# A change to a kernel

A Trainium2 kernel in Tile for eight cores. Each change is traced through the code before it is run; then its result is given, and at the end why.

## The inputs

From the reference program:

~~~python
D_MODEL = 1024
BATCH = 1
SEQ = 1024
DEPTH = 1
N_ATTN_HEADS = 8
ATTN_HEAD_DIM = 64
ATTN_WIDTH = N_ATTN_HEADS * ATTN_HEAD_DIM
N_REC_HEADS = 4
REC_HEAD_DIM = 128
REC_WIDTH = N_REC_HEADS * REC_HEAD_DIM
D_MIX = ATTN_WIDTH + REC_WIDTH
IN_COLS = 3 * ATTN_WIDTH + N_ATTN_HEADS + 4 * REC_WIDTH
SPLIT_POINTS = (ATTN_WIDTH, 2 * ATTN_WIDTH, 3 * ATTN_WIDTH,
                3 * ATTN_WIDTH + N_ATTN_HEADS,
                3 * ATTN_WIDTH + N_ATTN_HEADS + REC_WIDTH,
                3 * ATTN_WIDTH + N_ATTN_HEADS + 2 * REC_WIDTH,
                3 * ATTN_WIDTH + N_ATTN_HEADS + 3 * REC_WIDTH)
D_FF = 2816
CONV_WIDTH = 3
FOX_BLOCK = 128
HGRN_CHUNK = 64
LN_EPS = 1e-5
RMS_EPS = 1e-6
DEEPNORM_ALPHA = (2.0 * DEPTH) ** 0.25
DEEPNORM_BETA = (8.0 * DEPTH) ** -0.25
kernel_name = 'hybrid_fox_hgrn2_deepnorm'
_drawn_inputs = setup_float32
def setup_float32(seed: int = 0) -> dict:
    key = jax.random.key(0)
    ks = jax.random.split(key, 17)
    def nrm(k, shape, scale):
        return jax.random.normal(k, shape, jnp.float32) * scale
    col_scale = jnp.concatenate([
        jnp.ones((2 * ATTN_WIDTH,), jnp.float32),
        jnp.full((ATTN_WIDTH,), DEEPNORM_BETA, jnp.float32),
        jnp.ones((N_ATTN_HEADS + 2 * REC_WIDTH,), jnp.float32),
        jnp.full((REC_WIDTH,), DEEPNORM_BETA, jnp.float32),
        jnp.ones((REC_WIDTH,), jnp.float32)])
    return {
        'x': nrm(ks[0], (BATCH, SEQ, D_MODEL), 1.0),
        'ln_emb_g': 1.0 + nrm(ks[1], (D_MODEL,), 0.05),
        'ln_emb_b': nrm(ks[2], (D_MODEL,), 0.02),
        'w_in': nrm(ks[3], (DEPTH, D_MODEL, IN_COLS), D_MODEL ** -0.5) * col_scale,
        'fox_f_bias': 1.0 + nrm(ks[4], (DEPTH, N_ATTN_HEADS), 0.1),
        'fox_norm_g': 1.0 + nrm(ks[5], (DEPTH, ATTN_WIDTH), 0.05),
        'hgrn_lower_bounds': nrm(ks[6], (DEPTH, REC_WIDTH), 0.1),
        'hgrn_norm_g': 1.0 + nrm(ks[7], (DEPTH, REC_WIDTH), 0.05),
        'w_o': nrm(ks[8], (DEPTH, D_MIX, D_MODEL), D_MIX ** -0.5 * DEEPNORM_BETA),
        'ln_mix_g': 1.0 + nrm(ks[9], (DEPTH, D_MODEL), 0.05),
        'ln_mix_b': nrm(ks[10], (DEPTH, D_MODEL), 0.02),
        'w_up': nrm(ks[11], (DEPTH, D_MODEL, 2 * D_FF), D_MODEL ** -0.5 * DEEPNORM_BETA),
        'conv_w': nrm(ks[12], (DEPTH, CONV_WIDTH, 2 * D_FF), CONV_WIDTH ** -0.5),
        'conv_b': nrm(ks[13], (DEPTH, 2 * D_FF), 0.02),
        'w_down': nrm(ks[14], (DEPTH, D_FF, D_MODEL), D_FF ** -0.5 * DEEPNORM_BETA),
        'ln_ffn_g': 1.0 + nrm(ks[15], (DEPTH, D_MODEL), 0.05),
        'ln_ffn_b': nrm(ks[16], (DEPTH, D_MODEL), 0.02),
    }
def setup_float32(seed=0):
    import zlib
    import numpy as np
    out = dict(_drawn_inputs(seed))
    spreads = {}
    factors = {'fox_f_bias': 3.291,
     'fox_norm_g': 3.367,
     'hgrn_norm_g': 5.851,
     'ln_mix_b': 2.9,
     'conv_b': 8.0,
     'ln_ffn_b': 2.86}
    for name, (base, spread) in spreads.items():
        noise = np.random.default_rng([zlib.crc32(name.encode()), seed]).standard_normal(out[name].shape)
        drawn = base * np.exp(spread * noise) if base else spread * noise
        out[name] = __import__('jax').numpy.asarray(drawn.astype(out[name].dtype))
    for name, factor in factors.items():
        out[name] = (out[name] * factor).astype(out[name].dtype)
    return out
def setup_inputs():
    return {k: jnp.asarray(v).astype(jnp.bfloat16) for k, v in setup_float32(0).items()}
~~~

## The kernel

This version passes the check below.

~~~python
import numpy as np
import ml_dtypes
from concourse import mybir, bass
from concourse.libnrt import PhysicalAddress, get_dma_mask_from_physical, logical_to_physical_core_id, TRN2_NUM_CORES_PER_NODE
from concourse.kernels.custom_comms.operand import DstId, remote_transfer
AF = mybir.ActivationFunctionType
ALU = mybir.AluOpType
AX = mybir.AxisListType
BF = mybir.dt.bfloat16
F32 = mybir.dt.float32
U8 = mybir.dt.uint8
G = [list(range(8))]
NODE = TRN2_NUM_CORES_PER_NODE
ALPHA = 2.0 ** 0.25
NEG = -1e30
def input_shard_spec():
    return {"x": (None, ("core_a", "core_b", "hbm"), None)}
def _tables():
    bf = ml_dtypes.bfloat16
    p = np.arange(128)
    ident = np.eye(128, dtype=np.float32)
    m_qk = np.where(p[None, :] > p[:, None], NEG, 0.0)
    m_kq = np.where(p[None, :] < p[:, None], NEG, 0.0)
    ones = np.ones((128, 128))
    cbf = np.concatenate([ident, m_qk, m_kq, ones, ones / 128.0, ones / 1024.0], axis=1).astype(bf)
    tri = (p[:, None] <= p[None, :]).astype(np.float32)
    cf = np.concatenate([tri, np.ones((128, 128), np.float32)], axis=1)
    s, t = p[:, None], p[None, :]
    lv = []
    for h in (16, 8):
        lv.append((s // (2 * h) == t // (2 * h)) & (s % (2 * h) < h) & (t % (2 * h) >= h))
    lv.append((s // 8 == t // 8) & (s <= t))
    lmask = np.concatenate(lv, axis=1).astype(np.uint8)
    core = np.zeros((8, 128, 4), np.float32)
    vmask = np.zeros((2, 128, 128), np.uint8)
    vfill = np.zeros((2, 128, 128), np.float32)
    for par in range(2):
        vmask[par][:, par * 64:par * 64 + 64] = 1
        vfill[par][:, (1 - par) * 64] = 1.0
    for r in range(8):
        par = r % 2
        core[r, par * 64:par * 64 + 64, 0] = 1.0
        core[r, par * 64:par * 64 + 64, 1] = 0.125
        core[r, (1 - par) * 64, 1] = 1e-3
        core[r, :, 2] = par
        core[r, :, 3] = 1.0 if r else 0.0
    return cbf, cf, lmask, core, vmask, vfill.astype(bf)
def after(tc, inst, target, sync=True):
    cls = mybir.DependencyClass.Sync if sync else mybir.DependencyClass.NoSync
    tc.add_manual_dep(inst.ins, target.ins.name, mybir.DependencyInfo(cls, mybir.DependencyReason.DATA), reason="order")
def kernel(tc, ins, outs):
    nc = tc.nc
    V, S, T, P, D = nc.vector, nc.scalar, nc.tensor, nc.gpsimd, nc.sync
    x = ins["x"]
    w_in = ins["w_in"][0].rearrange("(k p) c -> p k c", p=128)
    out = outs[0]
    pid = nc.partition_id()
    h2 = pid // 2
    par = pid % 2
    cbf_n, cf_n, lm_n, core_n, vm_n, vf_n = _tables()
    t_cbf = nc.inline_tensor(cbf_n, name="t_cbf")
    t_cf = nc.inline_tensor(cf_n, name="t_cf")
    t_lm = nc.inline_tensor(lm_n, name="t_lm")
    t_core = nc.inline_tensor(core_n, name="t_core")
    t_vm = nc.inline_tensor(vm_n, name="t_vm")
    t_vf = nc.inline_tensor(vf_n, name="t_vf")
    with tc.sbuf_pool(name="pers", bufs=1) as pp:
        wup = pp.tile([128, 8, 5632], BF, name="wup")
        wo = pp.tile([128, 8, 1024], BF, name="wo")
        xn = [pp.tile([128, 8, 4, 128], BF, name=f"xn{i}", tag=f"xn{i}") for i in range(2)]
        xr = pp.tile([128, 8, 132], BF, name="xr")
        cb = pp.tile([128, 768], BF, name="cb")
        cvec = pp.tile([128, 34], F32, name="cvec")
        ctap = pp.tile([128, 176], F32, name="ctap")
        ctab = pp.tile([128, 4], F32, name="ctab")
        epst = pp.tile([128, 4], F32, name="epst")
        ident, mqk, mkq = cb[:, 0:128], cb[:, 128:256], cb[:, 256:384]
        ones_b, ones128, ones1024 = cb[:, 384:512], cb[:, 512:640], cb[:, 640:768]
        V.memset(epst[:, 0:1], 1e-5)
        V.memset(epst[:, 1:2], 1e-6)
        V.memset(epst[:, 2:3], 1e-5 / ALPHA ** 2)
        V.memset(epst[:, 3:4], 1.0)
        S.preload_act_table_set("natural_log_exp_and_others")
        with tc.sbuf_pool(name="ph1", bufs=1) as p1:
            xs = p1.tile([128, 1024], BF, name="xs", tag="probs", bufs=3)
            vr = p1.tile([16, 128], BF, name="vr")
            vr2 = p1.tile([18, 128], BF, name="vr2")
            tr0 = p1.tile([88, 128], BF, name="tr0")
            tr1 = p1.tile([88, 128], BF, name="tr1")
            wqk = p1.tile([128, 8, 128], BF, name="wqk")
            wv = p1.tile([128, 8, 72], BF, name="wv")
            wr = p1.tile([128, 4, 8, 128], BF, name="wr")
            fbb = p1.tile([128, 1], BF, name="fbb")
            fb = p1.tile([128, 1], F32, name="fb")
            cf = p1.tile([128, 256], F32, name="cf")
            lmask = p1.tile([128, 3, 128], U8, name="lmask")
            vaug = p1.tile([128, 8, 128], BF, name="vaug")
            for i in range(2):
                D.dma_start(out=xs[:, i * 512:(i + 1) * 512], in_=x[0][:, i * 512:(i + 1) * 512])
            S.dma_start(out=cb[:, 0:128], in_=t_cbf[:, 0:128])
            S.dma_start(out=vr[0:8, :], in_=ins["ln_emb_g"].rearrange("(k p) -> k p", p=128))
            S.dma_start(out=vr[8:16, :], in_=ins["ln_emb_b"].rearrange("(k p) -> k p", p=128))
            for i, base in ((1, 2056), (0, 1544), (3, 3080)):
                D.dma_start(out=wr[:, i], in_=w_in[:, :, bass.ds(h2 * 128 + base, 128)])
            D.dma_start(out=cb[:, 128:768], in_=t_cbf[:, 128:768])
            D.dma_start(out=ctab[:], in_=t_core[bass.ds(pid, 1)].rearrange("o p c -> (o p) c"))
            xT = [p1.tile([128, 4, 128], BF, name=f"xT{i}") for i in range(2)]
            with tc.psum_pool(name="ps0", bufs=1) as ps0:
                pv = ps0.tile([128, 16], BF, name="pv")
                st = p1.tile([128, 2, 6], F32, name="st")
                mv = p1.tile([128, 2], F32, name="mv")
                rs = p1.tile([128, 1], F32, name="rs")
                xh = p1.tile([128, 1024], BF, name="xh", tag="probs", bufs=3)
                for i in range(2):
                    V.bn_stats(st[:, i, :], xs[:, i * 512:(i + 1) * 512])
                V.bn_aggr(mv[:], st[:])
                S.activation(rs[:], mv[:, 1:2], AF.Ln, bias=epst[:, 0:1])
                rsi = S.activation(rs[:], rs[:], AF.Exp, scale=-0.5)
                sgt = S.preload_act_table_set("sigmoid_and_others")
                after(tc, sgt, rsi, sync=False)
                T.transpose(pv[:], vr[:], ident[0:16, 0:16])
                V.tensor_copy(cvec[:, 0:16], pv[:])
                for hh in range(2):
                    V.tensor_scalar(xh[:, hh * 512:(hh + 1) * 512], xs[:, hh * 512:(hh + 1) * 512], mv[:, 0:1], rs[:], ALU.subtract, ALU.mult)
                    pt = ps0.tile([128, 4, 128], BF, name=f"pt{hh}")
                    for k in range(4):
                        T.transpose(pt[:, k, :], xh[:, (hh * 4 + k) * 128:(hh * 4 + k + 1) * 128], ident)
                    for k in range(4):
                        kk_ = hh * 4 + k
                        if k % 2:
                            gate_act = S.activation(xT[hh][:, k, :], pt[:, k, :], AF.Identity, bias=cvec[:, 8 + kk_:9 + kk_], scale=cvec[:, kk_:kk_ + 1])
                        else:
                            gate_mm = V.tensor_scalar(xT[hh][:, k, :], pt[:, k, :], cvec[:, kk_:kk_ + 1], cvec[:, 8 + kk_:9 + kk_], ALU.mult, ALU.add)
                pwarm = ps0.tile([128, 512], F32, name="pwarm")
                for i in range(11):
                    wm = T.matmul(pwarm[:], lhsT=ident, rhs=xh[:, 0:512], start=True, stop=True)
                    after(tc, wm, gate_act)
            P.memset(vaug[:], 0.0)
            P.memset(vaug[:, :, bass.ds(64 - par * 64, 1)], 1.0)
            gfox = p1.tile([128, 1], F32, name="gfox")
            PT = p1.tile([128, 4, 128], BF, name="PT")
            P.memset(PT[:], 0.0)
            qa = p1.tile([128, 1024], BF, name="qa")
            ka = p1.tile([128, 1024], BF, name="ka")
            P.memset(qa[64:96, :], 0.0)
            P.memset(qa[64:67, :], 1.0)
            P.memset(ka[64:96, :], 0.0)
            P.memset(ka[96:97, :], 1.0)
            rmask = p1.tile([128, 4, 128], F32, name="rmask")
            P.memset(rmask[:], 1.0)
            P.memset(rmask[:, :, 0:1], 0.0)
            def lateload(dst, src):
                after(tc, D.dma_start(out=dst, in_=src), gate_mm)
            lateload(wv[:, :, 0:64], w_in[:, :, bass.ds(pid * 64 + 1024, 64)])
            lateload(wv[:, :, 64:72], w_in[:, :, 1536:1544])
            lateload(fbb[:], ins["fox_f_bias"][:, bass.ds(pid, 1)].partition_broadcast(128).rearrange("p a b -> p (a b)"))
            lateload(wqk[:, :, 0:64], w_in[:, :, bass.ds(pid * 64, 64)])
            lateload(wqk[:, :, 64:128], w_in[:, :, bass.ds(pid * 64 + 512, 64)])
            lateload(cf[:], t_cf[:, :])
            lateload(wr[:, 2], w_in[:, :, bass.ds(h2 * 128 + 2568, 128)])
            lateload(vr2[16:17, :], ins["fox_norm_g"][0].rearrange("(k p) -> k p", p=128)[bass.ds(h2, 1), :])
            lateload(vr2[17:18, :], ins["hgrn_norm_g"][0].rearrange("(k p) -> k p", p=128)[bass.ds(h2, 1), :])
            lateload(vr2[0:8, :], ins["ln_mix_g"][0].rearrange("(k p) -> k p", p=128))
            lateload(vr2[8:16, :], ins["ln_mix_b"][0].rearrange("(k p) -> k p", p=128))
            lateload(lmask[:], t_lm[:, :].rearrange("p (l c) -> p l c", l=3))
            lateload(tr0[:], ins["conv_w"][0, 0:2].rearrange("j (t c) -> (j t) c", c=128))
            lateload(tr1[0:44, :], ins["conv_w"][0, 2].rearrange("(t c) -> t c", c=128))
            lateload(tr1[44:88, :], ins["conv_b"][0].rearrange("(t c) -> t c", c=128))
            with tc.collective(replica_groups=G, shared_outs=[xn[0][:], xn[1][:]], sems=2) as cc:
                for i in range(2):
                    cc.remote_dma_broadcast_einops(xn[i][:], xT[i][:], remote_sem=cc.sems[i], repeat="R p k s -> S p R k s")
                for i in range(2):
                    cc.wait_inc(cc.sems[i], 16, acquire=[xn[i][:]])
            Lf = p1.tile([128, 512], F32, name="Lf")
            vrec = p1.tile([128, 4, 128], BF, name="vrec")
            silq = p1.tile([128, 512], BF, name="silq")
            kk = p1.tile([128, 512], BF, name="kk")
            gate = p1.tile([128, 512], BF, name="gate")
            lf = p1.tile([128, 8], F32, name="lf")
            zf = p1.tile([128, 8], F32, name="zf")
            fsend = p1.tile([128, 8, 132], BF, name="fsend")
            rsend = p1.tile([128, 8, 68], BF, name="rsend")
            rrecv = pp.tile([128, 8, 68], BF, name="rrecv")
            frecv = pp.tile([128, 8, 132], BF, name="frecv")
            with tc.psum_pool(name="psA", bufs=1, reuse_waits="tile") as psA:
                BUFS = {"h": 2, "s1": 2, "s2": 2, "pO": 1, "sm": 1}
                def bank(tag, shape=(128, 512), dt=F32):
                    return psA.tile(list(shape), dt, name="bk_" + tag, tag=tag, bufs=BUFS[tag])
                def half_rows(k):
                    return xn[k // 4][:, bass.ds(par * 4, 4), k % 4, :]
                pr = [bank("h"), bank("h"), bank("s1")]
                pq = [bank("s1"), bank("s2")]
                for kh_ in range(2):
                    for i, wi in enumerate((1, 0, 3)):
                        for k in range(kh_ * 4, kh_ * 4 + 4):
                            T.matmul(pr[i][:].rearrange("p (r s) -> p r s", r=4), lhsT=wr[:, wi, k, :], rhs=half_rows(k), start=k == 0, stop=k == 7)
                e_f = p1.tile([128, 512], F32, name="e_f", tag="e_", bufs=2)
                S.activation(e_f[:], pr[0][:], AF.Exp, scale=-1.0)
                V.tensor_scalar(e_f[:], e_f[:], 4.85e8, None, ALU.min)
                S.activation(Lf[:], e_f[:], AF.Ln, bias=1.0)
                bp = p1.tile([128, 4, 128], F32, name="bp")
                bpf = bp[:].rearrange("p c t -> p (c t)")
                V.tensor_tensor_scan(bpf, rmask[:].rearrange("p c t -> p (c t)"), Lf[:], 0.0, ALU.mult, ALU.add)
                s_f = p1.tile([128, 512], F32, name="s_f", tag="e_", bufs=2)
                S.activation(s_f[:], Lf[:], AF.Exp, scale=-1.0)
                V.tensor_tensor(kk[:], e_f[:], s_f[:], ALU.mult)
                e_q = p1.tile([128, 512], F32, name="e_q", tag="g_", bufs=2)
                S.activation(e_q[:], pr[1][:], AF.Exp, scale=-1.0)
                P.tensor_scalar(e_q[:], e_q[:], 1e18, None, ALU.min)
                S.activation(e_q[:], e_q[:], AF.Ln, bias=1.0)
                S.activation(e_q[:], e_q[:], AF.Exp, scale=-1.0)
                V.tensor_tensor(silq[:], pr[1][:], e_q[:], ALU.mult)
                e_g = p1.tile([128, 512], F32, name="e_g", tag="g_", bufs=2)
                S.activation(e_g[:], pr[2][:], AF.Exp, scale=-1.0)
                P.tensor_scalar(e_g[:], e_g[:], 1e18, None, ALU.min)
                S.activation(e_g[:], e_g[:], AF.Ln, bias=1.0)
                S.activation(e_g[:], e_g[:], AF.Exp, scale=-1.0)
                V.tensor_tensor(gate[:], pr[2][:], e_g[:], ALU.mult)
                V.tensor_copy(fb[:], fbb[:])
                for b in range(2):
                    pv = bank("pO" if b else "sm", (128, 4, 72))
                    for i in range(4):
                        t = b * 4 + i
                        for k in range(8):
                            T.matmul(pv[:, i, :], lhsT=xn[k // 4][:, t, k % 4, :], rhs=wv[:, k, :], start=k == 0, stop=k == 7)
                    V.tensor_scalar(zf[:, b * 4:b * 4 + 4], pv[:, :, bass.ds(pid + 64, 1)].rearrange("p t o -> p (t o)"), fb[:, 0:1], None, ALU.add)
                    V.tensor_copy(vaug[:, b * 4:b * 4 + 4, bass.ds(par * 64, 64)], pv[:, :, 0:64])
                az = p1.tile([128, 8], F32, name="az")
                V.scalar_tensor_tensor(az[:], zf[:], -1.0, zf[:], ALU.mult, ALU.min)
                ei = S.activation(az[:], az[:], AF.Exp)
                S.activation(az[:], az[:], AF.Ln, bias=1.0)
                V.scalar_tensor_tensor(lf[:], zf[:], 0.0, az[:], ALU.min, ALU.subtract)
                lpre = p1.tile([128, 8], F32, name="lpre")
                V.memset(lpre[:, 0:1], 0.0)
                V.tensor_tensor_scan(lpre[:, 1:8], rmask[:, 0, 1:8], lf[:, 0:7], 0.0, ALU.mult, ALU.add)
                pcs = bank("sm", (128, 8))
                T.matmul(pcs[:], lhsT=cf[:, 0:128], rhs=lf[:], start=True, stop=False)
                T.matmul(pcs[:], lhsT=cf[:, 128:256], rhs=lpre[:], start=False, stop=True)
                c3 = p1.tile([128, 8, 3], BF, name="c3")
                cr = p1.tile([128, 8], F32, name="cr")
                V.tensor_scalar(c3[:, :, 0], pcs[:], -1.0, None, ALU.mult)
                V.scalar_tensor_tensor(cr[:], pcs[:], -1.0, c3[:, :, 0], ALU.mult, ALU.subtract)
                V.tensor_copy(c3[:, :, 1], cr[:])
                V.tensor_tensor(c3[:, :, 2], cr[:], c3[:, :, 1], ALU.subtract)
                for b in range(2):
                    pcr = bank("s2")
                    for t in range(4):
                        T.matmul(pcr[0:3, t * 128:(t + 1) * 128], lhsT=c3[:, b * 4 + t, :], rhs=ident, start=True, stop=True)
                    S.copy(ka[64:67, b * 512:(b + 1) * 512], pcr[0:3, :])
                for n in range(2):
                    for k in range(8):
                        T.matmul(pq[n][:].rearrange("p (r s) -> p r s", r=4), lhsT=wqk[:, k, :], rhs=xn[k // 4][:, n * 4:n * 4 + 4, k % 4, :], start=k == 0, stop=k == 7)
                for n in range(2):
                    S.activation(qa[0:64, n * 512:(n + 1) * 512], pq[n][0:64, :], AF.Copy, scale=0.125)
                    S.copy(ka[0:64, n * 512:(n + 1) * 512], pq[n][64:128, :])
                pvr = bank("s2", (128, 4, 128))
                for st_ in range(4):
                    for k in range(8):
                        T.matmul(pvr[:, st_, :], lhsT=xn[k // 4][:, bass.ds(par * 4 + st_, 1), k % 4, :].rearrange("p o s -> p (o s)"), rhs=wr[:, 2, k, :], start=k == 0, stop=k == 7)
                S.copy(vrec[:], pvr[:])
                wu = ins["w_up"][0].rearrange("(k p) c -> p k c", p=128)
                wor = ins["w_o"][0].rearrange("(k p) c -> p k c", p=128)
                stream = []
                def load(dst, src, gate_inst):
                    d = D.dma_start(out=dst, in_=src)
                    if gate_inst is not None:
                        after(tc, d, gate_inst)
                    if len(stream) >= 3:
                        after(tc, d, stream[-3])
                    stream.append(d)
                def load_up(g, gate_inst):
                    for half in range(2):
                        c0 = half * 2816 + g * 256
                        load(wup[:, :, c0:c0 + 256], wu[:, :, c0:c0 + 256], gate_inst)
                for i in range(4):
                    load(wo[:, 2 * i:2 * i + 2, :], wor[:, 2 * i:2 * i + 2, :], gate_mm)
                for g in range(6):
                    load_up(g, gate_mm)
                eb = p1.tile([128, 4, 128], F32, name="eb")
                S.activation(eb[:], bp[:], AF.Exp, scale=-1.0)
                qh = p1.tile([128, 4, 128], BF, name="qh")
                q4 = silq[:].rearrange("p (c t) -> p c t", c=4)
                k4 = kk[:].rearrange("p (c t) -> p c t", c=4)
                kh = p1.tile([128, 4, 128], BF, name="kh")
                d0 = p1.tile([128, 512], F32, name="D", tag="D", bufs=3)
                e0 = p1.tile([128, 512], BF, name="E", tag="E", bufs=3)
                P.tensor_tensor(d0[:].rearrange("p (c t) -> p c t", c=4), bp[:], bp[:, :, 127:128].to_broadcast([128, 4, 128]), ALU.subtract)
                S.activation(e0[:], d0[:], AF.Exp)
                V.tensor_tensor(kh[:], k4, e0[:].rearrange("p (c t) -> p c t", c=4), ALU.mult)
                pkt = bank("h", (128, 4, 128), BF)
                for c in range(4):
                    T.transpose(pkt[:, c, :], kh[:, c, :], ident)
                khT = p1.tile([128, 4, 128], BF, name="khT")
                S.copy(khT[:], pkt[:])
                pU = bank("h", (128, 4, 128))
                for c in range(4):
                    T.matmul(pU[:, c, :], lhsT=khT[:, c, :], rhs=vrec[:, c, :], start=True, stop=True)
                Sf = p1.tile([128, 3, 128], F32, name="Sf")
                Sb = p1.tile([128, 4, 128], BF, name="Sb")
                V.tensor_copy(Sf[:, 0, :], pU[:, 0, :])
                for c in range(1, 4):
                    V.scalar_tensor_tensor(Sf[:, c, :] if c < 3 else Sb[:, 3, :], Sf[:, c - 1, :], eb[:, c, 127:128], pU[:, c, :], ALU.mult, ALU.add)
                P.tensor_copy(Sb[:, 0:3, :], Sf[:])
                P.tensor_tensor(qh[:], q4, eb[:], ALU.mult)
                ep = p1.tile([128, 4], F32, name="ep")
                V.memset(ep[:, 0:1], 1.0)
                for c in range(1, 4):
                    V.tensor_tensor(ep[:, c:c + 1], ep[:, c - 1:c], eb[:, c - 1, 127:128], ALU.mult)
                qf = p1.tile([128, 4, 128], BF, name="qf")
                P.tensor_tensor(qf[:], qh[:], ep[:].unsqueeze(2).to_broadcast([128, 4, 128]), ALU.mult)
                Sall = p1.tile([128, 8, 128], BF, name="Sall")
                Sx = p1.tile([128, 128], BF, name="Sx")
                with tc.collective(replica_groups=G, shared_outs=[Sall[:]], sems=1) as cc:
                    cc.remote_dma_broadcast_einops(Sall[:], Sb[:, 3, :], remote_sem=cc.sems[0], repeat="R p f -> S p R f")
                    cc.wait_inc(cc.sems[0], 16, acquire=[Sall[:]])
                pw = bank("sm", (128, 18), BF)
                T.transpose(pw[:], vr2[:], ident[0:18, 0:18])
                V.tensor_copy(cvec[:, 16:34], pw[:])
                pc = bank("sm", (128, 176), BF)
                T.transpose(pc[:, 0:88], tr0[:], ident[0:88, 0:88])
                T.transpose(pc[:, 88:176], tr1[:], ident[0:88, 0:88])
                V.tensor_copy(ctap[:], pc[:])
                tapv = ctap[:].rearrange("p (j t) -> p j t", j=4)
                V.tensor_scalar(tapv[:, :, 22:44], tapv[:, :, 22:44], 1.0 / ALPHA, None, ALU.mult)
                V.tensor_tensor(gfox[:], cvec[:, 32:33], ctab[:, 0:1], ALU.mult)
                h2p = (pid + 7) // 2
                for sgm in range(2):
                    for hh in range(2):
                        P.tensor_scalar(xr[:, hh * 4:hh * 4 + 4, sgm * 66 + 2:sgm * 66 + 66],
                                        xn[hh][:, bass.ds(h2 + 4 * sgm, 1), :, bass.ds(par * 64, 64)].rearrange("p o k s -> p (o k) s"), ALPHA, None, ALU.mult)
                        hr = h2p if sgm else (h2p + 4) % 8
                        P.tensor_scalar(xr[:, hh * 4:hh * 4 + 4, sgm * 66:sgm * 66 + 2],
                                        xn[hh][:, bass.ds(hr, 1), :, bass.ds(126 - par * 64, 2)].rearrange("p o k s -> p (o k) s"), ALPHA, None, ALU.mult)
                def level(li):
                    h = (64, 32, 16, 8)[li]
                    nb = 512 // (2 * h)
                    Dd = p1.tile([128, 512], F32, name="D", tag="D", bufs=3)
                    Ee = p1.tile([128, 512], BF, name="E", tag="E", bufs=3)
                    dv = Dd[:].rearrange("p (b t) -> p b t", b=nb)
                    ev = Ee[:].rearrange("p (b t) -> p b t", b=nb)
                    bv = bpf.rearrange("p (b t) -> p b t", b=nb)
                    eng = P
                    eng.tensor_tensor(dv, bv, bv[:, :, h - 1:h].to_broadcast([128, nb, 2 * h]), ALU.subtract)
                    S.activation(ev[:, :, 0:h], dv[:, :, 0:h], AF.Exp)
                    S.activation(ev[:, :, h:2 * h], dv[:, :, h:2 * h], AF.Exp, scale=-1.0)
                    M = p1.tile([128, 512], BF, name="M", tag="M", bufs=3)
                    mvw = M[:].rearrange("p (b t) -> p b t", b=nb)
                    V.tensor_tensor(mvw[:, :, 0:h], ev[:, :, 0:h], kk[:].rearrange("p (b t) -> p b t", b=nb)[:, :, 0:h], ALU.mult)
                    V.tensor_tensor(mvw[:, :, h:2 * h], ev[:, :, h:2 * h], silq[:].rearrange("p (b t) -> p b t", b=nb)[:, :, h:2 * h], ALU.mult)
                    pl = bank("h", (128, 4, 128))
                    for c in range(4):
                        T.matmul(pl[:, c, :], lhsT=M[:, c * 128:(c + 1) * 128], rhs=M[:, c * 128:(c + 1) * 128], start=True, stop=True)
                    if h == 64:
                        S.copy(PT[0:64, :, 64:128], pl[0:64, :, 64:128])
                    elif h == 32:
                        S.copy(PT[0:32, :, 32:64], pl[0:32, :, 32:64])
                        S.copy(PT[64:96, :, 96:128], pl[64:96, :, 96:128])
                    else:
                        V.copy_predicated(PT[:], lmask[:, li - 2, :].unsqueeze(1).to_broadcast([128, 4, 128]), pl[:])
                def diag8():
                    b8 = bpf.rearrange("p (b t) -> p b t", b=64)
                    Dd = p1.tile([128, 512], F32, name="D", tag="D", bufs=3)
                    Eq = p1.tile([128, 512], BF, name="E", tag="E", bufs=3)
                    Ek = p1.tile([128, 512], BF, name="E", tag="E", bufs=3)
                    Qd = p1.tile([128, 512], BF, name="Qd", tag="M", bufs=3)
                    Kd = p1.tile([128, 512], BF, name="Kd", tag="M", bufs=3)
                    P.tensor_tensor(Dd[:].rearrange("p (b t) -> p b t", b=64), b8, b8[:, :, 3:4].to_broadcast([128, 64, 8]), ALU.subtract)
                    S.activation(Eq[:], Dd[:], AF.Exp, scale=-1.0)
                    S.activation(Ek[:], Dd[:], AF.Exp)
                    V.tensor_tensor(Qd[:], Eq[:], silq[:], ALU.mult)
                    V.tensor_tensor(Kd[:], Ek[:], kk[:], ALU.mult)
                    pl = bank("h", (128, 4, 128))
                    for c in range(4):
                        T.matmul(pl[:, c, :], lhsT=Kd[:, c * 128:(c + 1) * 128], rhs=Qd[:, c * 128:(c + 1) * 128], start=True, stop=True)
                    V.copy_predicated(PT[:], lmask[:, 2, :].unsqueeze(1).to_broadcast([128, 4, 128]), pl[:])
                mx = p1.tile([128, 8, 2], F32, name="mx")
                mb = p1.tile([128, 8], BF, name="mb")
                def fox_max(i):
                    w = (i + 1) * 128
                    nch = 1 if w <= 512 else 2
                    for c in range(nch):
                        n0, n1 = c * 512, min(w, c * 512 + 512)
                        pS = bank("s1")
                        dg = n1 == w
                        T.matmul(pS[:, 0:n1 - n0], lhsT=qa[0:96, i * 128:w], rhs=ka[0:96, n0:n1], start=True, stop=not dg)
                        if dg:
                            T.matmul(pS[:, i * 128 - n0:w - n0], lhsT=ident, rhs=mqk, start=False, stop=True)
                        V.tensor_reduce(mx[:, i, c:c + 1], pS[:, 0:n1 - n0], AX.X, ALU.max)
                    V.tensor_reduce(mb[:, i:i + 1], mx[:, i, 0:nch], AX.X, ALU.max, negate=True)
                    pm = bank("sm", (128, 128))
                    T.matmul(pm[0:1, :], lhsT=mb[:, i:i + 1], rhs=ident, start=True, stop=True)
                    S.copy(qa[96:97, i * 128:w], pm[0:1, :])
                pO = {}
                def fox_out(i):
                    pr_ = p1.tile([128, 8, 128], BF, name="probs", tag="probs", bufs=3)
                    qsl = slice(i * 128, (i + 1) * 128)
                    for c in range(0, i + 1, 4):
                        pS = bank("s2", (128, 4, 128))
                        js = range(c, min(c + 4, i + 1))
                        for j in js:
                            lastj = j == js[-1]
                            if j == i:
                                T.matmul(pS[:, j - c, :], lhsT=ident, rhs=mkq, start=j == c, stop=False, skip_group_check=True)
                            T.matmul(pS[:, j - c, :], lhsT=ka[0:97, j * 128:(j + 1) * 128], rhs=qa[0:97, qsl], start=j == c and j != i, stop=lastj, skip_group_check=True)
                        S.activation(pr_[:, c:js[-1] + 1, :], pS[:, 0:len(js), :], AF.Exp)
                    if i % 4 == 0:
                        pO[i // 4] = bank("pO")
                    for j in range(i + 1):
                        T.matmul(pO[i // 4][:, (i % 4) * 128:(i % 4) * 128 + 128], lhsT=vaug[:, j, :], rhs=pr_[:, j, :], start=i % 4 == 0 and j == 0, stop=i % 4 == 3 and j == i, skip_group_check=True)
                def fox_norm(n):
                    sqf = p1.tile([128, 512], BF, name="sqf", bufs=1)
                    rf = p1.tile([128, 512], F32, name="rf", tag="g_", bufs=2)
                    S.activation(sqf[:], pO[n][:], AF.Square, scale=ctab[:, 1:2])
                    pss = bank("s2")
                    T.matmul(pss[:], lhsT=ones_b, rhs=sqf[:], start=True, stop=True)
                    og = p1.tile([128, 512], BF, name="og", tag="og", bufs=1)
                    rfb = p1.tile([128, 512], BF, name="rfb", tag="rfb", bufs=1)
                    S.activation(og[:], pO[n][:], AF.Copy, scale=gfox[:, 0:1])
                    S.activation(rf[:], pss[:], AF.Ln)
                    S.activation(rfb[:], rf[:], AF.Exp, scale=-0.5)
                    V.tensor_tensor(fsend[:, :, n * 66 + 2:n * 66 + 66], og[:].rearrange("p (s r) -> p s r", s=8),
                                    rfb[:].rearrange("p (s r) -> p s r", s=8), ALU.mult)
                def rec_out():
                    po = bank("h", (128, 4, 128))
                    for c in range(4):
                        T.matmul(po[:, c, :], lhsT=vrec[:, c, :], rhs=PT[:, c, :], start=c == 0, stop=False, skip_group_check=True)
                        if c:
                            T.matmul(po[:, c, :], lhsT=Sb[:, c - 1, :], rhs=qh[:, c, :], start=False, stop=False, skip_group_check=True)
                    V.tensor_scalar(Sx[:], Sall[:, bass.ds(h2 * 2, 1), :].rearrange("p o f -> p (o f)"), ctab[:, 2:3], None, ALU.mult)
                    pof = po[:].rearrange("p c t -> p (c t)")
                    T.matmul(pof, lhsT=Sx[:], rhs=qf[:].rearrange("p c t -> p (c t)"), start=False, stop=True, skip_group_check=True)
                    sq = p1.tile([128, 512], BF, name="sq")
                    S.activation(sq[:], pof, AF.Square)
                    pss = bank("h")
                    T.matmul(pss[:], lhsT=ones128, rhs=sq[:], start=True, stop=True)
                    rr = p1.tile([128, 512], F32, name="rr", tag="e_", bufs=2)
                    rrb = p1.tile([128, 512], BF, name="rrb")
                    S.activation(rr[:], pss[:], AF.Ln, bias=epst[:, 1:2])
                    S.activation(rrb[:], rr[:], AF.Exp, scale=-0.5)
                    V.scalar_tensor_tensor(rrb[:], gate[:], cvec[:, 33:34], rrb[:], ALU.mult, ALU.mult)
                    V.tensor_tensor(rsend[:, :, 2:66], pof.rearrange("p (s r) -> p s r", s=8), rrb[:].rearrange("p (s r) -> p s r", s=8), ALU.mult)
                    V.tensor_copy(rsend[:, 1:8, 0:2], rsend[:, 0:7, 64:66])
                    V.tensor_copy(rsend[:, 0, 66:68], rsend[:, 7, 64:66])
                P.memset(rsend[:, 0, 0:2], 0.0)
                P.memset(rsend[:, 1:8, 66:68], 0.0)
                P.memset(fsend[:, 0, 0:2], 0.0)
                level(0)
                level(1)
                fox_max(0)
                fox_max(1)
                level(2)
                fox_out(0)
                fox_max(2)
                level(3)
                fox_out(1)
                fox_max(3)
                diag8()
                fox_out(2)
                fox_max(4)
                rec_out()
                fox_out(3)
                fox_norm(0)
                for i in range(5, 8):
                    fox_max(i)
                    fox_out(i - 1)
                fox_out(7)
                fox_norm(1)
                V.tensor_copy(fsend[:, 1:8, 0:2], fsend[:, 0:7, 64:66])
                V.tensor_copy(fsend[:, 0, 66:68], fsend[:, 7, 64:66])
                V.tensor_copy(fsend[:, 1:8, 66:68], fsend[:, 0:7, 130:132])
            with tc.collective(replica_groups=G, shared_outs=[rrecv[:], frecv[:]], sems=2) as cc:
                cc.remote_dma_broadcast_einops(rrecv[:], rsend[:], remote_sem=cc.sems[0], rearrange="R p S f -> S p R f")
                cc.wait_inc(cc.sems[0], 16, acquire=[rrecv[:]])
                cc.remote_dma_broadcast_einops(frecv[:], fsend[:], remote_sem=cc.sems[1], rearrange="R p S f -> S p R f")
                cc.wait_inc(cc.sems[1], 16, acquire=[frecv[:]])
        with tc.sbuf_pool(name="ph2", bufs=1, reuse_waits="tile") as p2:
            wd = p2.tile([128, 22, 1024], BF, name="wd")
            gb = p2.tile([128, 2, 1024], BF, name="gb")
            x1T = p2.tile([128, 8, 132], BF, name="x1T")
            with tc.psum_pool(name="psE", bufs=1) as psE:
                fp = p2.tile([128, 4, 132], BF, name="fp")
                r2 = rrecv[:].rearrange("p (h o) f -> p h o f", o=2)
                f2 = frecv[:].rearrange("p (h o) f -> p h o f", o=2)
                V.tensor_tensor(r2[:, :, 1, 0:2], r2[:, :, 1, 0:2], r2[:, :, 0, 66:68], ALU.add)
                V.tensor_tensor(fp[:], f2[:, :, 0, :], f2[:, :, 1, :], ALU.add)
                z = p2.tile([128, 8, 132], BF, name="z")
                z2 = p2.tile([128, 8, 132], BF, name="z2")
                pst = psE.tile([128, 2, 132], F32, name="pst")
                pz = [psE.tile([128, 3, 132], F32, name=f"pz{b}") for b in range(3)]
                for m in range(8):
                    for j in range(4):
                        T.matmul(pz[m // 3][:, m % 3, :], lhsT=wo[:, 4 + j, m * 128:(m + 1) * 128], rhs=r2[:, j, :, 0:66], start=m % 3 == 0 and j == 0, stop=False, skip_group_check=True)
                gate2 = None
                for b in range(3):
                    nm = 3 if b < 2 else 2
                    m0 = b * 3
                    for i in range(nm):
                        for j in range(4):
                            mm = T.matmul(pz[b][:, i, :], lhsT=wo[:, j, (m0 + i) * 128:(m0 + i + 1) * 128], rhs=fp[:, j, :], start=False, stop=i == nm - 1 and j == 3, skip_group_check=True)
                            gate2 = gate2 or mm
                    V.tensor_tensor(z[:, m0:m0 + nm, :], pz[b][:, 0:nm, :], xr[:, m0:m0 + nm, :], ALU.add)
                    S.activation(z2[:, m0:m0 + nm, :], z[:, m0:m0 + nm, :], AF.Square)
                for g in range(6, 11):
                    load_up(g, gate2)
                wdr = ins["w_down"][0].rearrange("(k p) c -> p k c", p=128)
                for i in range(0, 22, 2):
                    load(wd[:, i:i + 2, :], wdr[:, i:i + 2, :], gate2)
                load(gb[:, 0, :], ins["ln_ffn_g"][0].partition_broadcast(128), gate2)
                load(gb[:, 1, :], ins["ln_ffn_b"][0].partition_broadcast(128), gate2)
                for m in range(8):
                    T.matmul(pst[:, 0, :], lhsT=ones1024, rhs=z[:, m, :], start=m == 0, stop=False, skip_group_check=True)
                for m in range(8):
                    T.matmul(pst[:, 1, :], lhsT=ones1024, rhs=z2[:, m, :], start=False, stop=m == 7, skip_group_check=True)
                mub = p2.tile([128, 132], BF, name="mub")
                musq = p2.tile([128, 132], F32, name="musq")
                var = p2.tile([128, 132], F32, name="var")
                rsb = p2.tile([128, 132], BF, name="rsb")
                S.activation(musq[:], pst[:, 0, :], AF.Square)
                V.tensor_copy(mub[:], pst[:, 0, :])
                V.tensor_tensor(var[:], pst[:, 1, :], musq[:], ALU.subtract)
                V.tensor_scalar(var[:], var[:], 0.0, None, ALU.max)
                S.activation(var[:], var[:], AF.Ln, bias=epst[:, 0:1])
                rsi = S.activation(rsb[:], var[:], AF.Exp, scale=-0.5)
                gel = S.preload_act_table_set("gelu_and_others")
                after(tc, gel, rsi, sync=False)
                V.tensor_tensor(z[:], z[:], mub[:].unsqueeze(1).to_broadcast([128, 8, 132]), ALU.subtract)
                for hh in range(2):
                    V.tensor_tensor(z[:, hh * 4:hh * 4 + 4, :], z[:, hh * 4:hh * 4 + 4, :], rsb[:].unsqueeze(1).to_broadcast([128, 4, 132]), ALU.mult)
                    for m in range(hh * 4, hh * 4 + 4):
                        if m % 4 == 3:
                            S.activation(x1T[:, m, :], z[:, m, :], AF.Identity, bias=cvec[:, 24 + m:25 + m], scale=cvec[:, 16 + m:17 + m])
                        else:
                            V.tensor_scalar(x1T[:, m, :], z[:, m, :], cvec[:, 16 + m:17 + m], cvec[:, 24 + m:25 + m], ALU.mult, ALU.add)
                V.tensor_scalar(x1T[:, :, 0:2], x1T[:, :, 0:2], ctab[:, 3:4], None, ALU.mult)
            x1o = p2.tile([128, 8, 128], BF, name="x1o")
            for a in range(2):
                P.tensor_copy(x1o[:, :, a * 64:a * 64 + 64], x1T[:, :, a * 66 + 2:a * 66 + 66])
            ob = p2.tile([128, 1024], BF, name="ob")
            g4 = [pp.tile([128, 2, 8, 256], BF, name=f"g4{i}", tag=f"xn{i}") for i in range(2)]
            for i in range(2):
                P.memset(g4[i][:].rearrange("p a b c -> p (a b c)").bitcast(mybir.dt.uint32), 0)
            with tc.psum_pool(name="psF", bufs=1) as psF:
                pout = psF.tile([128, 2, 512], F32, name="pout")
                hT = p2.tile([128, 22, 128], BF, name="hT")
                def up(g):
                    pu = psF.tile([128, 2, 2, 66], F32, name="pu", bufs=6)
                    for half in range(2):
                        c0 = half * 2816 + g * 128
                        for k in range(8):
                            T.matmul(pu[:, half].rearrange("p a b -> p (a b)"), lhsT=wup[:, k, c0:c0 + 128], rhs=x1T[:, k, :], start=k == 0, stop=k == 7)
                    cv = p2.tile([128, 2, 2, 64], F32, name="cv", bufs=3)
                    ga = p2.tile([128, 2, 64], F32, name="ga", bufs=3)
                    for half in range(2):
                        t = half * 22 + g
                        S.activation(cv[:, half], pu[:, half, :, 2:66], AF.Identity, bias=tapv[:, 3, t:t + 1], scale=tapv[:, 2, t:t + 1])
                        V.scalar_tensor_tensor(cv[:, half], pu[:, half, :, 1:65], tapv[:, 1, t:t + 1], cv[:, half], ALU.mult, ALU.add)
                        V.scalar_tensor_tensor(cv[:, half], pu[:, half, :, 0:64], tapv[:, 0, t:t + 1], cv[:, half], ALU.mult, ALU.add)
                        if half == 0:
                            gi = S.activation(ga[:], cv[:, 0], AF.Gelu)
                            after(tc, gi, gel, sync=False)
                    V.tensor_tensor(hT[:, g, :].rearrange("p (a b) -> p a b", a=2), ga[:], cv[:, 1], ALU.mult)
                    return gi
                def down(g):
                    for n in range(2):
                        T.matmul(pout[:, n, :], lhsT=hT[:, g, :], rhs=wd[:, g, n * 512:(n + 1) * 512], start=False, stop=g == 21, skip_group_check=True)
                up(0)
                up(1)
                for m in range(8):
                    T.matmul(pout[:, m // 4, (m % 4) * 128:(m % 4) * 128 + 128], lhsT=x1o[:, m, :], rhs=ident,
                             start=m % 4 == 0, stop=False, skip_group_check=True)
                for g in range(2, 22):
                    gi = up(g)
                    down(g - 2)
                lnt2 = S.preload_act_table_set("natural_log_exp_and_others")
                after(tc, lnt2, gi, sync=False)
                down(20)
                down(21)
                st2 = p2.tile([128, 2, 6], F32, name="st2")
                mv2 = p2.tile([128, 2], F32, name="mv2")
                rs2 = p2.tile([128, 2], F32, name="rs2")
                xh2 = p2.tile([128, 1024], BF, name="xh2")
                for i in range(2):
                    V.bn_stats(st2[:, i, :], pout[:, i, :])
                V.bn_aggr(mv2[:], st2[:])
                S.activation(rs2[:, 0:1], mv2[:, 1:2], AF.Ln, bias=epst[:, 2:3])
                S.activation(rs2[:, 0:1], rs2[:, 0:1], AF.Exp, scale=-0.5)
                V.scalar_tensor_tensor(rs2[:, 1:2], mv2[:, 0:1], -1.0, rs2[:, 0:1], ALU.mult, ALU.mult)
                ov = out[0].rearrange("(g s p) f -> g p s f", g=2, s=8, p=64)
                for c in range(4):
                    sl = slice(c * 256, (c + 1) * 256)
                    src = pout[:, c // 2, (c % 2) * 256:(c % 2) * 256 + 256]
                    if c % 2:
                        V.tensor_scalar(xh2[:, sl], src, rs2[:, 0:1], rs2[:, 1:2], ALU.mult, ALU.add)
                    else:
                        S.activation(xh2[:, sl], src, AF.Identity, bias=rs2[:, 1:2], scale=rs2[:, 0:1])
                    V.tensor_tensor(xh2[:, sl], xh2[:, sl], gb[:, 0, sl], ALU.mult)
                    V.tensor_tensor(ob[:, sl], xh2[:, sl], gb[:, 1, sl], ALU.add)
                with tc.collective(replica_groups=G, shared_outs=[g4[0][:], g4[1][:]], sems=4) as cc:
                    for arm in tc.SwitchCoreId([mybir.EngineType.Pool], n=4 * NODE):
                        base = arm.logical - arm.logical % 8
                        me = arm.logical % 8
                        p0 = logical_to_physical_core_id(base, arm.node_id_4)
                        m = get_dma_mask_from_physical(arm.pa.phys, p0)
                        for i in range(4):
                            cc.remote_dma_fused([remote_transfer(dst_ids=[DstId(rid=arm.pa.rid, pnc=PhysicalAddress.from_phys(p0).pnc)], dma_engine_mask=m,
                                                                 remote_sem=cc.sems[i].sem, src=ob[:, i * 256:(i + 1) * 256], dst=g4[i // 2][:, i % 2, me, :])])
                        if me == 0:
                            for i in range(4):
                                cc.wait_inc(cc.sems[i], 4 * 16 + 4 * 8, acquire=[g4[i // 2][:, i % 2]])
                for i in range(4):
                    sl = slice(i * 256, (i + 1) * 256)
                    D.dma_start(out=ov[0][:, :, sl], in_=g4[i // 2][0:64, i % 2])
                    S.dma_start(out=ov[1][:, :, sl], in_=g4[i // 2][64:128, i % 2])
~~~

## The check

Each version is built for the chip and then run in the instruction-level simulator with its race detector on. The run must end, and the outputs must be finite and agree with the reference within bounds. A version can fail by a data race, a semaphore race, a deadlock, NaN or inf, wrong values, a read of memory that it has not written, or a refusal by the build. The simulator fills memory that was never written with NaN and refuses most reads of bytes that still belong to an earlier tile. Tile gives a tile its slot at its first write; tiles of one tag take their slots in the order in which the code first writes them, while other ready work may be reordered; a deadlock over slots is found when the kernel is built.

## Change 1, to the kernel above

~~~diff
--- before.py
+++ after.py
@@ -116,8 +116,6 @@
                 V.bn_aggr(mv[:], st[:])
                 S.activation(rs[:], mv[:, 1:2], AF.Ln, bias=epst[:, 0:1])
                 rsi = S.activation(rs[:], rs[:], AF.Exp, scale=-0.5)
-                sgt = S.preload_act_table_set("sigmoid_and_others")
-                after(tc, sgt, rsi, sync=False)
                 T.transpose(pv[:], vr[:], ident[0:16, 0:16])
                 V.tensor_copy(cvec[:, 0:16], pv[:])
                 for hh in range(2):
@@ -534,11 +532,11 @@
                 V.tensor_scalar(x1T[:, :, 0:2], x1T[:, :, 0:2], ctab[:, 3:4], None, ALU.mult)
             x1o = p2.tile([128, 8, 128], BF, name="x1o")
             for a in range(2):
-                P.tensor_copy(x1o[:, :, a * 64:a * 64 + 64], x1T[:, :, a * 66 + 2:a * 66 + 66])
+                xoi = P.tensor_copy(x1o[:, :, a * 64:a * 64 + 64], x1T[:, :, a * 66 + 2:a * 66 + 66])
             ob = p2.tile([128, 1024], BF, name="ob")
             g4 = [pp.tile([128, 2, 8, 256], BF, name=f"g4{i}", tag=f"xn{i}") for i in range(2)]
             for i in range(2):
-                P.memset(g4[i][:].rearrange("p a b c -> p (a b c)").bitcast(mybir.dt.uint32), 0)
+                after(tc, P.memset(g4[i][:].rearrange("p a b c -> p (a b c)").bitcast(mybir.dt.uint32), 0), xoi, sync=False)
             with tc.psum_pool(name="psF", bufs=1) as psF:
                 pout = psF.tile([128, 2, 512], F32, name="pout")
                 hT = p2.tile([128, 22, 128], BF, name="hT")
~~~

### Trace

1. The diff, in order.
 - Hunk 1 removes `sgt = S.preload_act_table_set("sigmoid_and_others")` and its NoSync edge from `rsi`. It touches the ScalarE table state only; no buffer, bank or semaphore.
 - Hunk 2a names the result of `P.tensor_copy(x1o..., x1T...)` as `xoi`; after the loop it holds the a=1 copy.
 - Hunk 2b adds a NoSync edge from `xoi` to each of the two `P.memset(g4[i]...)` on GpSimd. g4 tiles use tags `xn0` and `xn1` in `pp`, bufs=1.

2. Which table does each ScalarE activation need once the preload is gone? Before it, `S.preload_act_table_set("natural_log_exp_and_others")` is issued, followed by Ln and Exp on `rs`. Between the removed line and the next Ln or Exp stand only `S.activation(xT..., AF.Identity...)` for k=1,3 of each half. The Trainium skill page on activation tables says cheap functions such as identity and copy appear in every set as filler, so Identity runs in the ln/exp set. Next comes `S.activation(e_f[:], pr[0][:], AF.Exp, scale=-1.0)`, and the stretch up to `gel` uses Exp, Ln, Copy and Square. Exp and Ln are both in the still-active set. The old text switched to sigmoid and printed no explicit switch back before e_f, so loads there had to be inserted anyway; the new text needs fewer. Square carries the smallest ULP budget, with identity and relu, and its need is unchanged.

3. Does any later line use `sgt`? Searching the printed code: the later `after` calls name `gate_act`, `gate_mm`, `rsi`, `gel`, `gi` and `stream[-3]`. `sgt` occurs only in the removed pair. `rsi` is reassigned at `rsi = S.activation(rsb[:], ...)` before `after(tc, gel, rsi, sync=False)`. No name is left undefined.

4. Direction of `after(tc, inst, target)`: it calls `tc.add_manual_dep(inst.ins, target.ins.name, ...)`, with first argument the instruction that comes later. Check against existing uses: `after(tc, wm, gate_act)` makes the warm matmul follow the gate, `after(tc, d, stream[-3])` makes a load follow an earlier load. So the new line makes memset follow `xoi`. The target is traced earlier, both are on GpSimd, and `P.memset` returns an instruction handle as `P.tensor_copy` does. The expression `after(tc, P.memset(...), xoi, sync=False)` evaluates the memset first, so it exists when the edge is recorded.

5. Can the edge close a slot cycle? g4[0] takes slot `xn0` at its first write, the memset, and needs release of `xn[0]`. Readers of xn: the projections, `pvr`, and the xr loop `P.tensor_scalar(xr[...], xn[hh][...])`. Now the memset also needs x1o, hence x1T, z, `pz`, fp, frecv, the collective. Does anything on that chain wait for g4? g4's readers are the final collective and the output DMAs; its other writer is the remote transfer. None feeds x1T. xr is read by z, so xr precedes x1o already, consistent in direction. No cycle.

6. Does another tile sit between, needing the memset early? x1o, ob, hT live in `p2`; `pout` and `pu` in psF. up(0) reads x1T and wup only. The identity matmul reads x1o, produced before the memsets. So delaying the memsets delays no consumer on this core.

7. Do remote writes race the memset, since it now runs later? Core 0 receives ob pieces from cores 0..7 into `g4[i // 2][:, i % 2, me, :]`. If core 0's memset came after a peer's write, zeros would overwrite it. The final collective declares `shared_outs=[g4[0][:], g4[1][:]]`; the same construct carries xn and Sall, where peers' slots need a readiness signal. Tile page: a collective's peers wait for its ready signals. That signal depends on the declared g4 access, hence on the memset of the same tile through tile history. A NoSync edge moves the memset within the Pool queue only; it removes no dependency. The collective is traced after it.

8. NoSync and the Pool cores: the skill's warning on GpSimd is that consecutive Pool instructions are no barrier across its cores. Here the memset writes g4 and `xoi` writes x1o, disjoint memory, so no data rests on the edge. Slot release for xn keeps its own tracked waits on xn readers, including TensorE.

9. Space: no tile added, no shape changed, tags unchanged. The bitcast to uint32 covers 2*8*256 bf16, 4096 elements, 2048 words, as before.

10. Weighing: the riskiest new point is the later memset against peers' writes into g4, closed by `shared_outs=[g4[0][:], g4[1][:]]`, whose readiness follows the memset. The table removal leaves Ln and Exp in their proper set. A pass is forecast.

Verdict before the run: it passes the check (chance of passing: 94 in 100).

### Result

The version passed the check.

## Why change 1 passed

A near version read memory that it had not written, or went out of bounds:

~~~text
concourse.bass_interp.WorkerFailure: Worker process crashed during simulation: 7 (exit code 1), 8 (exit code 1)
Worker 7 raised RuntimeError: Attempt to read data for sbuf tensor g40_1002 (id: 122) accessed memory that's potentially conflicting with
- xn0_106 (line 70, id: 8)
(The other workers' errors are in this exception's `raised`, and on stderr.)
~~~

From that version to this one:

~~~diff
--- before.py
+++ after.py
@@ -533,7 +533,9 @@
             x1o = p2.tile([128, 8, 128], BF, name="x1o")
             for a in range(2):
-                P.tensor_copy(x1o[:, :, a * 64:a * 64 + 64], x1T[:, :, a * 66 + 2:a * 66 + 66])
+                xoi = P.tensor_copy(x1o[:, :, a * 64:a * 64 + 64], x1T[:, :, a * 66 + 2:a * 66 + 66])
             ob = p2.tile([128, 1024], BF, name="ob")
             g4 = [pp.tile([128, 2, 8, 256], BF, name=f"g4{i}", tag=f"xn{i}") for i in range(2)]
+            for i in range(2):
+                after(tc, P.memset(g4[i][:].rearrange("p a b c -> p (a b c)").bitcast(mybir.dt.uint32), 0), xoi, sync=False)
             with tc.psum_pool(name="psF", bufs=1) as psF:
                 pout = psF.tile([128, 2, 512], F32, name="pout")
~~~

The weak place is g4 on cores 1 to 7. All cores run the output DMAs that read `g4[i // 2]`, but the remote transfers land only on the base core of the eight, and only the `me == 0` arm announces counts with `cc.wait_inc`. A core whose g4 is never filled still reads it. `cc.wait_inc` declares that a semaphore will gain a count; it writes no bytes.

What keeps this right is the local `P.memset(g4[i]...)`. It is the first write of the tile, so it gives g4 the slot of tag `xn0` or `xn1` after the last xn access, and it fills every byte the DMAs read.

The near version differs only in the lines of the shown hunk: it has no memset and no `xoi`. Its message says worker 7 read g40, which potentially conflicts with xn0, the earlier tile of the same tag. The reading instruction is not named, but in the printed code the only lines that read `g4` are the output DMAs. The rule, from the stated check, is that most reads of bytes still belonging to an earlier tile are refused; this one was.

The added edge only places the memsets behind the x1o copy in Pool order. The dropped sigmoid preload is harmless: by the Trainium skill's page on activation LUTs, Identity is filler in every set, and Ln and Exp share the active one.

On a chip. No chip run of this version is shown, and a pass in the simulator leaves that open.

The trace in hindsight. The forecast was right, but the reasons are partial: step 7 took the memset only as a possible overwriter of peers' data, never as the sole filler of g4 on cores 1 to 7. Steps 2, 4 and 5 settle the table set and the edge.

Step 3: "the later `after` calls name" a list that omits `gate_inst`, which also carries `gate2`.
Step 5: "g4's readers are the final collective" is false; its `src` is `ob`, and g4 is `dst`.
Step 6: "up(0) reads x1T and wup only" is false; it also reads `tapv`.

Step 9's 4096 elements and 2048 words recount correctly. Step 7 infers the ready signal's dependence on the memset from tile history; the pass is consistent with that inference.

To carry over. When a collective fills a buffer on one core but all cores read it afterwards, check that each core writes the buffer locally first, especially if the buffer reuses an older tile's slot; then check that an edge which moves that write keeps it before the collective.
